# Conditioned block: bidirectional state-space, Fourier and pooling mixers, convolutional feed-forward

A Trainium2 kernel in Tile, and a series of changes to it. Each change is traced through the code, then its result is given.

The kernel normalises and modulates 1024 tokens and a 256-token context, and keeps each modulated operand as a high and a low F32R part, so that each product is formed from three matmuls. It projects channel blocks with `proj_feat` and runs other work between the matmuls through `mids`: decay matrices, state steps, chunk outputs, and the `ada_rows` calls that write parts of the conditioning vector to the DRAM scratch `adar`. The mixed features are multiplied by `w_out`, whose columns are gated by `g1b`, added to the scaled input, normalised, modulated again and passed to a convolutional feed-forward part. SBUF tiles share slots by tag (`q0` to `q15`, `X0` to `X3`, `EM0`, `EM1` and others), and PSUM has the two-bank tag A and the one-bank tag B. Tile orders the engines and DMAs by the accesses to each tile, and a new tile on a tag with `bufs=1` waits until the accesses to the earlier one are done.

## The inputs

The reference program's inputs, by name, type and shape:

~~~text
x: float32 [1, 1024, 1024]
c: float32 [1, 1024]
ctx: float32 [1, 256, 1024]
c_ctx: float32 [1024]
w_ada: float32 [1, 1024, 6144]
b_ada: float32 [1, 6144]
w_in: float32 [1, 1024, 2064]
ssd_conv_w: float32 [1, 3, 1024]
ssd_conv_b: float32 [1, 1024]
ssd_dt_bias: float32 [1, 2, 8]
ssd_a_log: float32 [1, 2, 8]
ssd_d: float32 [1, 8]
ssd_norm_w: float32 [1, 512]
fnet_w: float32 [1, 4, 64, 64]
pool_w: float32 [1, 4, 64, 64]
pool_scale: float32 [1, 256]
w_out: float32 [1, 1024, 1024]
ln1_g: float32 [1, 1024]
ln1_b: float32 [1, 1024]
ffn_w_up: float32 [1, 1024, 5632]
ffn_conv_w: float32 [1, 3, 3, 5632]
ffn_conv_b: float32 [1, 5632]
ffn_w_down: float32 [1, 2816, 1024]
ln2_g: float32 [1, 1024]
ln2_b: float32 [1, 1024]
~~~

## The kernel

This version passes the check below. Parts that the changes do not touch are left out, as marked.

~~~python
import math
from contextlib import ExitStack
import concourse.bass as bass
import concourse.tile as tile
from concourse import mybir
from concourse._compat import with_exitstack
F32 = mybir.dt.float32
F32R = mybir.dt.float32r
AF = mybir.ActivationFunctionType
ALU = mybir.AluOpType
PSUM = bass.MemoryType.PSUM
P = 128
D = 1024
T = 1024
NT = T // P
KD = D // P
NCTX = 256
DFF = 2816
NPAIR = DFF // P
ALPHA = 2.0 ** 0.25
EPS = 1e-6
def rev_ap(t, hi, n):
    a = t[:, hi : hi + 1]
    return bass.AP(a.tensor, a.offset, [list(a.ap[0]), [-1, n]])
# ... lines 25 to 30 left out
):
    nc = tc.nc
    V, S, G, TE = nc.vector, nc.scalar, nc.gpsimd, nc.tensor
    dbg = dbg or {}
    def dump(name, ap):
        if name in dbg:
            nc.sync.dma_start(dbg[name], ap)
# ... lines 38 to 40 left out
    cp = ctx.enter_context(tc.tile_pool(name="cp", bufs=1))
    hp = ctx.enter_context(tc.tile_pool(name="hp", bufs=1))
    ps = ctx.enter_context(tc.tile_pool(name="ps", bufs=1, space=PSUM))
    sm = ctx.enter_context(tc.tile_pool(name="sm", bufs=2))
    qp = ctx.enter_context(tc.tile_pool(name="qp", bufs=1))
    slx = ExitStack()
    sl = slx.enter_context(tc.tile_pool(name="sl", bufs=1))
    def psa(name):
        return ps.tile([P, 1024], F32, tag="A", name=name, bufs=2)
    def psb(name):
        return ps.tile([P, 512], F32, tag="B", name=name, bufs=4)
    def qt(tag, name, shape=(P, 1024), dt=F32):
        return qp.tile(list(shape), dt, tag=tag, name=name)
    rings = {"raw": ("wr0", "wr1"), "W": ("W0", "W1"), "EM": ("EM0", "EM1"), "wp": ("w0", "w1")}
    turn = {}
    def ring(key, name, shape=(P, 1024), dt=F32):
        i = turn[key] = turn.get(key, -1) + 1
        return qt(rings[key][i % len(rings[key])], name, shape, dt)
    def half(tag, name, shape=(P, 512), dt=F32):
        return sl.tile(list(shape), dt, tag=tag, name=name, bufs=2)
    mat = cp.tile([P, 4, P], F32, name="mat")
    nc.sync.dma_start(mat, k_mat)
    ident, tri_f, tri_b, ones = mat[:, 0, :], mat[:, 1, :], mat[:, 2, :], mat[:, 3, :]
    prow = qt("q15", "prow", [P, P])
    V.memset(prow, 0.0)
    r0 = 0
    for src in (c, c_ctx, ssd_conv_w, ssd_conv_b, ssd_norm_w, pool_scale, b_ada[:, 0:2048]):
        v = src
        while len(v.shape) > 1 and v.shape[0] == 1:
            v = v[0]
        v = v.rearrange("t (r q) -> (t r) q", q=P) if len(v.shape) == 2 else v.rearrange("(r q) -> r q", q=P)
        n = v.shape[0]
        nc.sync.dma_start(prow[r0 : r0 + n, :], v)
        r0 += n
    tp = psb("prow_t")
    TE.transpose(tp[:, :P], prow, ident)
    col = cp.tile([P, 70], F32, name="col")
    V.tensor_copy(col, tp[:, :70])
    V.tensor_scalar(col[:, 62:70], col[:, 62:70], 1.0, None, op0=ALU.add)
    sil = cp.tile([P, KD, 32], F32, tag="sil", name="sil")
# ... lines 81 to 83 left out
    def cw(tap, tl):
        return col[:, 16 + tap * 8 + tl : 17 + tap * 8 + tl]
    def cb(tl):
        return col[:, 40 + tl : 41 + tl]
    def htile(tag, name):
        return hp.tile([P, KD, 512], F32R, tag=tag, name=name)
    def newton(r, v, n, name):
        t = sm.tile([P, n], F32, tag=f"rt{n}", name=f"{name}_t")
        V.tensor_tensor(t, r, r, op=ALU.mult)
        V.tensor_tensor(t, t, v, op=ALU.mult)
        V.tensor_scalar(t, t, -0.5, 1.5, op0=ALU.mult, op1=ALU.add)
        q = sm.tile([P, n], F32, tag=f"rq{n}", name=f"{name}_q")
        V.tensor_tensor(q, r, t, op=ALU.mult)
        return q
    def rstd(var, n, name, scale=1.0):
        v = sm.tile([P, n], F32, tag=f"rv{n}", name=f"{name}_v")
        V.tensor_scalar(v, var, scale, EPS, op0=ALU.mult, op1=ALU.add)
        s = sm.tile([P, n], F32, tag=f"rs{n}", name=f"{name}_s")
        S.activation(s, v, AF.Sqrt)
        r = sm.tile([P, n], F32, tag=f"rr{n}", name=f"{name}_r")
        V.reciprocal(r, s)
        return newton(r, v, n, name)
    def ln_stats(srcs, name):
        n = len(srcs)
        mv = sm.tile([P, n, 2], F32, tag=f"bmv{n}", name=f"{name}_mv")
        for i, src in enumerate(srcs):
            st = sm.tile([P, 2, 6], F32, tag="bst", name=f"{name}_st{i}")
            for j in range(2):
                V.bn_stats(st[:, j, :], src[:, j * 512 : (j + 1) * 512])
            V.bn_aggr(mv[:, i, :], st)
        r = rstd(mv[:, :, 1], n, name)
        nmr = sm.tile([P, n], F32, tag=f"nmr{n}", name=f"{name}_nmr")
        V.scalar_tensor_tensor(nmr, mv[:, :, 0], -1.0, r, op0=ALU.mult, op1=ALU.mult)
        return mv[:, :, 0], r, nmr
    def modulate(xns, c0, c1, sc, sh, hi, lo, tmps, lo_eng, name):
        n = len(xns)
        w, kk = n * P, 4 // n
        for k0 in range(c0, c1, kk):
            pt = psb(f"{name}_{k0}")
            for k in range(kk):
                for i, xn in enumerate(xns):
                    TE.transpose(pt[:, k * w + i * P : k * w + i * P + P], xn[:, (k0 + k) * P : (k0 + k + 1) * P], ident)
            tmp = tmps()
            a = hi(k0, k0 + kk)
            for k in range(kk):
                src = pt[:, k * w : (k + 1) * w]
                S.activation(a[:, k, :], src, AF.Identity, bias=sh(k0 + k), scale=sc(k0 + k))
                V.tensor_scalar(tmp[:, k * w : k * w + w], src, sc(k0 + k), sh(k0 + k), op0=ALU.mult, op1=ALU.add)
            lo_eng().tensor_tensor(lo(k0, k0 + kk), tmp[:, 0:512].rearrange("p (k n) -> p k n", n=w), a.bitcast(F32),
                                   op=ALU.subtract)
    def cycle(*items):
        st = [-1]
        def nxt():
            st[0] += 1
            return items[st[0] % len(items)]
        return nxt
    def split(raw, hi, lo, eng=None):
        S.activation(hi, raw, AF.Identity)
        (eng or G).tensor_tensor(lo, raw, hi.bitcast(F32), op=ALU.subtract)
    ZW = 264
    def wraw(name):
        return ring("raw", name, [P, 4, ZW])
    wtags = cycle(("wh0", "wl0"), ("wh1", "wl1"))
    def wblock(c0, name, tags=None):
        raw = wraw(f"{name}_r")
        rv = raw[:].rearrange("p a b -> p (a b)")[:, 0:1024].rearrange("p (k n) -> p k n", n=P)
        nc.sync.dma_start(rv, w_in[:, c0 : c0 + P].rearrange("(k p) n -> p k n", p=P))
        th, tl = tags or wtags()
        wh, wl = qt(th, f"{name}_h", [P, KD, P], F32R), qt(tl, f"{name}_l", [P, KD, P], F32R)
        split(rv, wh[:], wl[:])
        return wh, wl
    def zload(j, q):
        raw = wraw(f"zb{j}{q}_r")
        rows = w_in[q * 512 : (q + 1) * 512, :].rearrange("(k p) n -> p k n", p=P)
        if j == 0:
            nc.sync.dma_start(raw[:, :, 0:16], rows[:, :, 1536:1552])
            nc.sync.dma_start(raw[:, :, 16:ZW], rows[:, :, 0:248])
        else:
            nc.sync.dma_start(raw, rows[:, :, 248:512])
        return raw
    def zsplit(j, q, raw, tags):
        wh, wl = qt(tags[0], f"zb{j}{q}_h", [P, 4, ZW], F32R), qt(tags[1], f"zb{j}{q}_l", [P, 4, ZW], F32R)
        split(raw[:], wh[:], wl[:])
        return wh, wl
    xr = {}
    def load_x(t):
        xr[t] = qt(f"q{t}", f"xr{t}")
        nc.sync.dma_start(xr[t], x[t * P : (t + 1) * P, :])
    wa = {}
    watag = cycle(*(f"q{i}" for i in range(8, 14)))
    def load_wa(hf, kk):
        wa[hf, kk] = qt(watag(), f"wa{hf}{kk}", [P, 2, 512])
        src = w_ada[kk * P : (kk + 1) * P, 0:2048].rearrange("p (s n) -> p s n", s=2)
        nc.sync.dma_start(wa[hf, kk], src[:, :, hf * 512 : hf * 512 + 512])
# ... lines 178 to 190 left out
    for q in range(2):
        zb[1, q] = zsplit(1, q, zr[q], (f"X{2 * q}", f"X{2 * q + 1}"))
    ctxr = [qt(f"q{14 + a}", f"ctxr{a}") for a in range(2)]
    for a in range(2):
        nc.sync.dma_start(ctxr[a], ctx_in[a * P : (a + 1) * P, :])
    hh = [htile("H0", "hh0"), htile("H1", "hh1")]
    hl = [htile("H2", "hl0"), htile("H3", "hl1")]
    ada1 = sl.tile([P, 2, 8, 2], F32, name="ada1")
    def ada_half(hf):
        pm = psb(f"pm{hf}")
        for kk in range(KD):
            for s in range(2):
                TE.matmul(pm[32 * s : 32 * s + 32, :], sil[:, kk, :], wa[hf, kk][:, s, :], start=kk == 0,
                          stop=kk == KD - 1)
        arow = half("xw", f"arow{hf}")
        V.tensor_copy(arow[0:64, :], pm[0:64, :])
        pcol = psb(f"pcol{hf}")
        for q in range(4):
            TE.transpose(pcol[:, q * 64 : q * 64 + 64], arow[0:64, q * P : q * P + P], ident[0:64, 0:64])
        f = slice(hf * 4, hf * 4 + 4)
        pcv = pcol[:, 0:256].rearrange("p (q s j) -> p s q j", s=2, j=32)
        bias = col[:, 54:70].rearrange("p (s f) -> p s f", s=2)[:, :, f]
        V.tensor_tensor(ada1[:, :, f, :], pcv[:, :, :, 0:2], bias.unsqueeze(3).broadcast_to([P, 2, 4, 2]), op=ALU.add)
    tmps = cycle(lambda: half("xw", "ht"), lambda: half("bc", "ht"))
    def latents(gi, c0, c1):
        modulate([xr[4 * gi + i] for i in range(4)], c0, c1, lambda k: ada1[:, 1, k, 0:1], lambda k: ada1[:, 0, k, 0:1],
                 lambda a, b: hh[gi][:, a:b, :], lambda a, b: hl[gi][:, a:b, :], lambda: tmps()(), cycle(G, V, G), f"h{gi}")
    def norm(dst, src, mu, r, nmr, i, eng):
        if eng is S:
            S.activation(dst, src, AF.Identity, bias=nmr[:, i : i + 1], scale=r[:, i : i + 1])
        else:
            eng.tensor_scalar(dst, src, mu[:, i : i + 1], r[:, i : i + 1], op0=ALU.subtract, op1=ALU.mult)
    st = ln_stats([xr[t] for t in range(4)], "ln1_0")
    for i in range(4):
        norm(xr[i], xr[i], *st, i, V)
    def d3(name):
        return sl.tile([P, 10, 16], F32, name=name)
    dtr = sl.tile([P, 10, 16], F32, tag="dtr", name="dtr")
    zs = nc.dram_tensor("z_scratch", [T, 512], F32, kind="Internal").ap()
    def dt_perm(ap):
        return ap.rearrange("p (d g h) -> p d g h", d=2, g=2)
    def dt_out(tl):
        return dtr[:, tl, :].rearrange("p (g d h) -> p d g h", d=2, g=2)
    def zmm(pt, j, t, k, first, last):
        wh, wl = zb[j, k // 4]
        ah = hh[t // 4][:, k, (t % 4) * P : (t % 4 + 1) * P]
        al = hl[t // 4][:, k, (t % 4) * P : (t % 4 + 1) * P]
        for i, (a, b) in enumerate(((ah, wh), (ah, wl), (al, wh))):
            TE.matmul(pt[:, j * 512 : j * 512 + ZW], a, b[:, k % 4, :], start=first and i == 0, stop=last and i == 2)
    def z_out(t, pt):
        V.tensor_copy(dt_out(t), dt_perm(pt[:, 0:16]))
        zst = ring("EM", f"zst{t}", [P, 512])
        S.activation(zst[:, 0:248], pt[:, 16:ZW], AF.Silu)
        S.activation(zst[:, 248:512], pt[:, 512 : 512 + ZW], AF.Silu)
        nc.sync.dma_start(zs[t * P : (t + 1) * P, :], zst)
    ada_half(0)
    latents(0, 0, 4)
    ada_half(1)
    latents(0, 4, 8)
    st = ln_stats([xr[t] for t in range(4, 8)], "ln1_1")
    for i in range(4):
        norm(xr[4 + i], xr[4 + i], *st, i, S if i % 2 else V)
    for t in range(4):
        pt = psa(f"pz{t}")
        for j in range(2):
            for k in range(KD):
                zmm(pt, j, t, k, k == 0, k == KD - 1)
        z_out(t, pt)
    latents(1, 0, 8)
    hch = [qt(f"q{8 + i}", f"hch{i}", [P, 4, NCTX], F32R) for i in range(2)]
    hcl = [qt(f"q{10 + i}", f"hcl{i}", [P, 4, NCTX], F32R) for i in range(2)]
    st = ln_stats([ctxr[0], ctxr[1]], "ln1_2")
    for i in range(2):
        norm(ctxr[i], ctxr[i], *st, i, S if i % 2 else V)
    adar = nc.dram_tensor("ada_scratch", [32, P], F32, kind="Internal").ap()
    aacc = {}
    ptags = [("W0", "W1", "q1", "q2", "q3")[i % 5] for i in range(10)]
    ptags += [("W0", "W1", "X0", "X1", "X2", "X3")[i % 6] for i in range(22)]
    def ada_piece(i):
        j, kk, q = i // 16, (i % 16) // 2, i % 2
        o = 2048 + j * 2048 + q * 1024
        if i % 16 < 2:
# ... lines 273 to 275 left out
        t = qt(ptags[i], f"wad{i}")
        nc.sync.dma_start(t, w_ada[kk * P : (kk + 1) * P, o : o + 1024])
        av = aacc[j, q][:]
        if i % 2:
            S.activation(t, t, AF.Identity, scale=sil[:, kk, 0:1])
            G.tensor_tensor(av, av, t, op=ALU.add)
        else:
            V.scalar_tensor_tensor(av, t, sil[:, kk, 0:1], av, op0=ALU.mult, op1=ALU.add)
    def ada_rows(j):
        pt = psb(f"pada{j}")
        arw = half("xw", f"arw{j}")
        for b in range(4):
            TE.matmul(pt[32 * b : 32 * b + 32, :], ones[:, 0:32], aacc[j, b // 2][:, (b % 2) * 512 : (b % 2) * 512 + 512],
                      start=True, stop=True)
        S.copy(arw, pt)
        for b in range(4):
            nc.sync.dma_start(adar[j * 16 + b * 4 : j * 16 + b * 4 + 4, :].rearrange("(o a) b -> o (a b)", o=1),
                              arw[32 * b : 32 * b + 1, :])
    npiece = [0]
    def pieces(n):
        for _ in range(n):
            if npiece[0] < 32:
                ada_piece(npiece[0])
                npiece[0] += 1
    for t in range(4, 8):
        pt = psa(f"pz{t}")
        for j in range(2):
            for k in range(KD):
                zmm(pt, j, t, k, k == 0, k == KD - 1)
        z_out(t, pt)
        pieces(2)
    wnext = wblock(512 + 4 * P, "wx4", ("q12", "q13"))
    modulate(ctxr, 0, 8, lambda k: ada1[:, 1, k, 1:2], lambda k: ada1[:, 0, k, 1:2],
             lambda a, b: hch[a // 4][:, a % 4 : a % 4 + b - a, :], lambda a, b: hcl[a // 4][:, a % 4 : a % 4 + b - a, :],
             lambda: tmps()(), cycle(G, V), "hc")
    def proj_feat(w, pt, mids=()):
        mids = list(mids)
        wh, wl = w
        for k in range(KD):
            for i, (a, b) in enumerate(((wh, hh), (wh, hl), (wl, hh))):
                for q in range(2):
                    TE.matmul(pt[:, q * 512 : q * 512 + 512], a[:, k, :], b[q][:, k, :],
                              start=k == 0 and i == 0, stop=k == KD - 1 and i == 2)
            if k % 2 == 1 and mids:
                for f in mids.pop(0):
                    f()
    def proj_ctx(whk, wlk, pt):
        i = 0
        for k in range(KD):
            ch_, cl_ = hch[k // 4][:, k % 4, :], hcl[k // 4][:, k % 4, :]
            for a, b in ((whk(k), ch_), (whk(k), cl_), (wlk(k), ch_)):
                TE.matmul(pt[:, 0:NCTX], a, b, start=i == 0, stop=i == 23)
                i += 1
    def dt_ctx():
        pt = psb("pdtc")
        proj_ctx(lambda k: zb[0, k // 4][0][:, k % 4, 0:P], lambda k: zb[0, k // 4][1][:, k % 4, 0:P], pt)
        dct = half("xw", "dct", [P, NCTX])
        V.tensor_copy(dct[0:16, :], pt[0:16, 0:NCTX])
        return dct
    par = sl.tile([P, 40], F32, name="par")
# ... lines 336 to 339 left out
    pe = sl.tile([P, 2, 17], F32, name="pe")
    nc.sync.dma_start(pe, k_pool)
    parp = sl.tile([P, 32], F32, name="parp")
# ... lines 343 to 345 left out
    def b10(ap):
        return ap.unsqueeze(1).broadcast_to([P, 10, 16])
    dtv, etot, ecs, ncs = (d3(n) for n in ("dtv", "etot", "ecs", "ncs"))
    nea = sl.tile([P, 16], F32, name="nea")
    wdec = sl.tile([P, 10, 16], F32, name="wdec")
    scr = nc.dram_tensor("cs_scratch", [P, P], F32, kind="Internal").ap()
    dts = {}
    def dsel(ap, d):
        return ap.rearrange("p (t d h) -> p t d h", d=2, h=4)[:, :, d, :]
    def dv(t, tl, d):
        return t[:, tl, :].rearrange("p (g d h) -> p g d h", g=2, d=2)[:, :, d, :]
# ... lines 357 to 400 left out
    def decay_c():
        csf = dts["cs"].rearrange("p t n -> p (t n)")
        pt = psb("pcsT")
        TE.transpose(pt[:, 0:P], csf[:, 0:128], ident)
        csT = half("xw", "csT", [P, P])
        V.tensor_copy(csT, pt[:, 0:P])
        nc.sync.dma_start(scr, csT)
    blocks = [("B", 4), ("C", 6), ("B", 5), ("C", 7), ("x", 0), ("x", 1), ("x", 2), ("x", 3)]
    bT, cT, btok, xtok = [None] * 2, [None] * 2, [None] * 2, [None] * 4
    btc = sl.tile([P, 2, 256], F32, name="btc")
    xtc = [None]
    def xch(ch):
        return xtok[ch // 2][:, ch % 2, :]
    def conv1d(pt, n, tl, acc):
        S.activation(acc[:, 0:n], pt[:, 0:n], AF.Identity, bias=cb(tl), scale=cw(1, tl))
        V.scalar_tensor_tensor(acc[:, 1:n], pt[:, 0 : n - 1], cw(0, tl), acc[:, 1:n], op0=ALU.mult, op1=ALU.add)
        V.scalar_tensor_tensor(acc[:, 0 : n - 1], pt[:, 1:n], cw(2, tl), acc[:, 0 : n - 1], op0=ALU.mult, op1=ALU.add)
        S.activation(acc[:, 0:n], acc[:, 0:n], AF.Silu)
    def block_a(bi, w, mids):
        kind, tl = blocks[bi]
        pt = psa(f"px{tl}")
        proj_feat(w, pt, mids)
        if kind == "B":
            dst = bT[tl - 4] = qt(f"q{tl - 4}", f"bT{tl}")
        elif kind == "C":
            dst = cT[tl - 6] = qt(f"q{tl - 4}", f"cT{tl}")
        else:
            dst = qt(f"q{6 + tl % 2}", f"cv{tl}")
        acc = None
        if kind != "C":
            ptc = psb(f"pc{tl}")
            proj_ctx(lambda k: w[0][:, k, :], lambda k: w[1][:, k, :], ptc)
        conv1d(pt, T, tl, dst)
        if kind != "C":
            acc = half("xw", f"cvc{tl}", [P, NCTX])
            conv1d(ptc, NCTX, tl, acc)
        return kind, tl, dst, acc
    def block_b(kind, tl, dst, acc):
        if kind == "C":
            return
        tt = psa(f"tt{tl}")
        for q in range(NT):
            TE.transpose(tt[:, q * P : (q + 1) * P], dst[:, q * P : (q + 1) * P], ident)
        if kind == "x":
            if tl == 0:
                xtok[:] = [qt(f"X{i}", f"xt{i}", [P, 2, 512]) for i in range(4)]
                xtc[0] = qt("q14", "xtc", [P, 2, 512])
            for q in range(4):
                (V.tensor_copy if q % 2 else S.copy)(xtok[q][:, :, tl * P : (tl + 1) * P],
                                                     tt[:, q * 256 : (q + 1) * 256].rearrange("p (a n) -> p a n", n=P))
        else:
            btok[tl - 4] = qt(f"q{tl}", f"btok{tl}", [P, NT, P])
            V.tensor_copy(btok[tl - 4], tt[:].rearrange("p (a n) -> p a n", n=P))
        tt = psb(f"ttc{tl}")
        for q in range(2):
            TE.transpose(tt[:, q * P : (q + 1) * P], acc[:, q * P : (q + 1) * P], ident)
        o = xtc[0][:, :, tl * P : (tl + 1) * P] if tl < 4 else btc[:, :, (tl - 4) * P : (tl - 3) * P]
        V.tensor_copy(o, tt[:, 0:256].rearrange("p (a n) -> p a n", n=P))
    t12 = mat[:, 1:3, :]
    ms = nc.dram_tensor("m_scratch", [NT, P, 1024], F32, kind="Internal").ap()
    def chunk_pre(ch, g):
        l = slice(ch * P, ch * P + P)
        pg = psb(f"pg{ch}{g}")
        TE.matmul(pg[:, 0:P], bT[g][:, l], cT[g][:, l], start=True, stop=True)
        eu = ring("EM", f"EU{ch}{g}", [P, 2, 4, P])
        E, U = eu[:, 0], eu[:, 1]
        gt = sl.tile([P, 2, P], F32, tag="gt", name=f"gt{ch}{g}")
        V.tensor_tensor(gt, pg[:, 0:P].unsqueeze(1).broadcast_to([P, 2, P]), t12, op=ALU.mult)
        f = g * 8
        V.tensor_tensor(U, gt[:, 0, :].unsqueeze(1).broadcast_to([P, 4, P]),
                        dtv[:, ch, f : f + 4].unsqueeze(2).broadcast_to([P, 4, P]), op=ALU.mult)
        for h in range(4):
            f, b = g * 8 + h, g * 8 + 4 + h
            if h % 2 == 0:
                bc = half("bc", f"bc{ch}{g}{h}", [P, 2, 2, P])
                r = scr[ch * 16 + f : ch * 16 + f + 1, :]
                nc.sync.dma_start(bc, bass.AP(r.tensor, r.offset, [[0, P], [4 * P, 2], [P, 2], [1, P]]))
                G.tensor_tensor(E[:, h : h + 2, :], bc[:, 0],
                                ncs[:, ch, f : f + 2].unsqueeze(2).broadcast_to([P, 2, P]), op=ALU.add)
            V.scalar_tensor_tensor(E[:, h, :], bc[:, 1, h % 2, :], ncs[:, ch, b : b + 1], E[:, h, :], op0=ALU.add,
                                   op1=ALU.min)
            V.scalar_tensor_tensor(U[:, h, :], gt[:, 1, :], dtv[:, ch, b : b + 1], U[:, h, :], op0=ALU.mult, op1=ALU.add)
        S.activation(E, E, AF.Exp)
        G.tensor_tensor(U, U, E, op=ALU.mult)
        nc.sync.dma_start(ms[ch][:, g * 512 : g * 512 + 512], U.rearrange("p a b -> p (a b)"))
    order = (4, 5, 6, 7, 3, 2, 1, 0)
    pres = [(ch, 0) for ch in order] + [(ch, 1) for ch in order]
    def pre(n):
        return [lambda a=pres.pop(0): chunk_pre(*a) for _ in range(min(n, len(pres)))]
    dct = [None]
    def dtc():
        dct[0] = dt_ctx()
    todo = {0: [[dtc], [], [], [lambda: decay_a(dct[0])]], 1: [[], [lambda: block_b(*prev)], [], [decay_b]],
            2: [[], [decay_c], [], []]}
    prev = None
    for bi in range(8):
        w = wnext
        if bi < 7:
            wnext = wblock(512 + blocks[bi + 1][1] * P, f"wx{blocks[bi + 1][1]}")
        else:
            wnext = wblock(1552, "wf0")
        mids = todo.get(bi) or [[], [lambda p=prev: block_b(*p)], pre(1), pre(2)]
        if bi in (1, 4):
            mids[3].append(lambda: ada_rows(bi // 4))
        prev = block_a(bi, w, mids)
        pieces((8, 6, 6, 32, 0, 0, 0, 0)[bi])
    ss = nc.dram_tensor("s_scratch", [NT, P, 2, 512], F32, kind="Internal").ap()
    def xweight(eng, src, tl, d, name):
        xw = half("xw", name, [P, 2, 256])
        eng.tensor_tensor(xw[:].rearrange("p g (h q) -> p g h q", q=64),
                          src.rearrange("p (g h q) -> p g h q", g=2, q=64),
                          dv(wdec, tl, d).unsqueeze(3).broadcast_to([P, 2, 4, 64]), op=ALU.mult)
        return xw
    stag = [cycle("q6", "q7"), cycle("q12", "q13")]
    state = [None, None]
    def init_state(d):
        pt = psb(f"pinit{d}")
        xw = [xweight(V if j else G, xtc[0][:, j, :], 8 + j, d, f"xwc{d}{j}") for j in range(2)]
        for g in range(2):
            for j in range(2):
                TE.matmul(pt[:, g * 256 : g * 256 + 256], btc[:, j, g * P : g * P + P], xw[j][:, g, :],
                          start=j == 0, stop=j == 1)
        state[d] = qt(stag[d](), f"st{d}_0", [P, 2, 256])
        S.copy(state[d], pt[:].rearrange("p (g n) -> p g n", g=2))
        nc.sync.dma_start(ss[7 * d][:, d, :], state[d][:].rearrange("p g n -> p (g n)"))
    def state_step(n, d):
        ch = 7 - n if d else n
        xw = xweight(G, xch(ch), ch, d, f"xw{d}_{ch}")
        pt = psb(f"pst{d}_{ch}")
        for g in range(2):
            TE.matmul(pt[:, g * 256 : g * 256 + 256], btok[g][:, ch, :], xw[:, g, :], start=True, stop=True)
# ... lines 532 to 538 left out
    def steps(n):
        return [lambda: state_step(n, 0), lambda: state_step(n, 1)]
    PQW = [None]
    def four_weights():
        pq = qt("q15", "PQW", [P, 768])
        G.memset(pq, 0.0)
        PQ = pq[:, 0:512].rearrange("p (j q n) -> p j q n", j=2, q=2)
# ... lines 546 to 563 left out
    def four_fold(j, f, tag):
        feo = qt(tag, f"feo{j}")
        fe, fo = feo[:, 0:512], feo[:, 512:1024]
        fu = qt("q9", f"fu{j}", [P, 512])
        S.copy(fu, f[:, 512:1024])
        r = rev_ap(fu, 511, 511)
        V.tensor_copy(fe[:, 0:1], f[:, 0:1])
        V.memset(fo[:, 0:1], 0.0)
        V.tensor_tensor(fe[:, 1:512], f[:, 1:512], r, op=ALU.add)
        V.tensor_tensor(fo[:, 1:512], f[:, 1:512], r, op=ALU.subtract)
        ex = sm.tile([P, 4], F32, tag="fex", name=f"fex{j}")
        V.tensor_copy(ex[:, 0:1], fu[:, 0:1])
        V.tensor_reduce(ex[:, 2:4], f[:].rearrange("p (n e) -> p e n", e=2), axis=mybir.AxisListType.X, op=ALU.add)
        V.tensor_tensor(ex[:, 1:2], ex[:, 2:3], ex[:, 3:4], op=ALU.subtract)
        return feo, ex
    fts = {}
    def four_chan(j, feo, ex):
        PQ = PQW[0][0]
# ... lines 582 to 593 left out
        yx = sm.tile([P, 3], F32, tag="fyx", name=f"fyx{j}")
# ... lines 595 to 607 left out
        def strided(ap, first, step, n):
            a = ap[:, first : first + 1]
            return bass.AP(a.tensor, a.offset, [list(a.ap[0]), [step, n]])
# ... lines 611 to 619 left out
    W = T + 32
    def proj_p(j, w, mids):
        pt = psa(f"pp{j}")
        proj_feat(w, pt, mids)
        t = qt(f"q{8 + j}", f"pT{j}", [P, W])
        G.memset(t[:, 0:16], 0.0)
        G.memset(t[:, T + 16 : W], 0.0)
        S.copy(t[:, 16 : T + 16], pt)
        return t
    def pool_sums(j, p):
        def wt(name):
            return ring("W", f"{name}_{j}", [P, W])
# ... lines 632 to 652 left out
    def pool_mix(j, p):
        pw = PQW[0][1]
        pt = psa(f"ppool{j}")
        for q in range(2):
            TE.matmul(pt[:, q * 512 : q * 512 + 512], pw[:, j, :], p[:, 16 + q * 512 : 528 + q * 512], start=True,
                      stop=True)
        S.activation(p[:, 0:T], pt, AF.Identity, scale=col[:, 52 + j : 53 + j])
    zzt = cycle(*(["bc"]))
    yT = [None] * 4
    ytag = {2: "q0", 3: "q12", 1: "q13", 0: "q7"}
    lastc = [None]
    loads = {}
    def chunk_load(ch):
        M = ring("EM", f"M{ch}", [P, 8, P])
        nc.sync.dma_start(M[:].rearrange("p a b -> p (a b)"), ms[ch])
        st = ring("S", f"S{ch}", [P, 2, 512])
        nc.sync.dma_start(st, ss[ch])
        zz = half("bc", f"z{ch}")
        nc.sync.dma_start(zz, zs[ch * P : (ch + 1) * P, :])
        loads[ch] = M, st, zz
    rings["S"] = ("q10", "q11")
    rings["t1"] = ("q4",)
    def chunk_y(ch):
        l = slice(ch * P, ch * P + P)
        xt = xch(ch)
        M, st, zz = loads[ch]
        y = half("xw", f"y{ch}")
        G.tensor_tensor(y[:].rearrange("p (h q) -> p h q", q=64), xt.rearrange("p (h q) -> p h q", q=64),
                        dcol.unsqueeze(2).broadcast_to([P, 8, 64]), op=ALU.mult)
        po = psa(f"po{ch}")
        for g in range(2):
            for d in range(2):
                TE.matmul(po[:, (g * 2 + d) * 256 : (g * 2 + d) * 256 + 256], cT[g][:, l],
                          st[:, d, g * 256 : g * 256 + 256], start=True, stop=True)
        pd = psb(f"pd{ch}")
        for i in range(8):
            TE.matmul(pd[:, i * 64 : i * 64 + 64], M[:, i, :], xt[:, i * 64 : i * 64 + 64], start=True, stop=True)
        t1 = ring("t1", f"t1_{ch}", [P, 2, 2, 256])
        V.tensor_tensor(t1[:].rearrange("p g d (h q) -> p (g d h) q", q=64), po[:].rearrange("p (a q) -> p a q", q=64),
                        ecs[:, ch, :].unsqueeze(2).broadcast_to([P, 16, 64]), op=ALU.mult)
        yv = y[:].rearrange("p (g n) -> p g n", g=2)
        V.tensor_tensor(y, y, pd, op=ALU.add)
        for d in range(2):
            G.tensor_tensor(yv, yv, t1[:, :, d, :], op=ALU.add)
        V.tensor_tensor(y, y, zz, op=ALU.mult)
        ssq = sm.tile([P, 2], F32, tag="ss", name=f"ss{ch}")
        for g in range(2):
            S.activation(zz[:, g * 256 : g * 256 + 256], y[:, g * 256 : g * 256 + 256], AF.Square,
                         accum_out=ssq[:, g : g + 1])
        v = sm.tile([P, 2], F32, tag="sv", name=f"sv{ch}")
        V.tensor_scalar(v, ssq, 1.0 / 256.0, EPS, op0=ALU.mult, op1=ALU.add)
        r = sm.tile([P, 2], F32, tag="sr", name=f"sr{ch}")
        S.activation(r, v, AF.Ln)
        S.activation(r, r, AF.Exp, scale=-0.5)
        r = newton(r, v, 2, f"ssn{ch}")
        V.tensor_tensor(yv, yv, r.unsqueeze(2).broadcast_to([P, 2, 256]), op=ALU.mult)
        return ch, y
    def chunk_out(ch, y):
        py = psb(f"pyt{ch}")
        for k in range(4):
            TE.transpose(py[:, k * P : k * P + P], y[:, k * P : k * P + P], ident)
        if yT[ch // 2] is None:
            yT[ch // 2] = qt(ytag[ch // 2], f"yT{ch // 2}", [P, 4, 256])
        V.tensor_tensor(yT[ch // 2][:, :, (ch % 2) * P : (ch % 2) * P + P], py[:].rearrange("p (k n) -> p k n", n=P),
                        col[:, 48:52].unsqueeze(2).broadcast_to([P, 4, P]), op=ALU.mult)
    def Y(i):
        def f():
            if i < NT:
                cur = chunk_y(order[i])
            if i > 0:
                chunk_out(*lastc[0])
            if i < NT:
                lastc[0] = cur
            if i + 2 < NT:
                chunk_load(order[i + 2])
        return f
    lnexp = nc.scalar.preload_act_table_set("natural_log_exp_and_others")
    tc.keep_in_program_order(lnexp)
    rest = pre(16)
    w, wnext = wnext, wblock(1552 + P, "wf1")
    pf = psa("pf0")
    proj_feat(w, pf, [rest[0:1], [lambda: block_b(*prev)], [lambda: init_state(0)], [lambda: init_state(1)] + rest[1:2]])
    f0 = four_fold(0, pf, "q14")
    w, wnext = wnext, wblock(1808, "wp0")
    pf = psa("pf1")
    proj_feat(w, pf, [steps(0) + rest[2:3], steps(1), steps(2) + rest[3:], steps(3)])
    chunk_load(order[0])
    f1 = four_fold(1, pf, "q1")
    w, wnext = wnext, wblock(1808 + P, "wp1")
    p0 = proj_p(0, w, [steps(4), steps(5), steps(6) + [four_weights], [Y(0)]])
    chunk_load(order[1])
    four_chan(0, *f0)
    pool_sums(0, p0)
    p1 = proj_p(1, wnext, [[Y(1)], [lambda: four_dft(0, f0[0])], [Y(2)], []])
    four_chan(1, *f1)
    Y(3)()
# ... lines 749 to 751 left out
    pool_mix(0, p0)
    Y(5)()
    Y(6)()
    pool_mix(1, p1)
    Y(7)()
    Y(8)()
    wotag = [("wh0", "wl0"), ("wh1", "wl1"), ("X2", "X3"), ("q6", "q15"), ("X0", "X1"), ("q4", "EM0"), ("q10", "q11"),
             ("q2", "q3")]
    KO = (4, 0, 1, 2, 3, 6, 5, 7)
    rings["wraw"] = ("wr0", "wr1", "W0", "W1")
    wo = {}
    g1b = qt("q5", "g1b")
    nc.sync.dma_start(g1b, adar[0:8, :].rearrange("a b -> (a b)").partition_broadcast(P))
    for i, k in enumerate(KO):
        raw = ring("wraw", f"wor{k}")
        nc.sync.dma_start(raw, w_out[k * P : (k + 1) * P, :])
        (G if i % 2 else V).tensor_tensor(raw, raw, g1b, op=ALU.mult)
        wo[k] = qt(wotag[i][0], f"woh{k}", dt=F32R), qt(wotag[i][1], f"wol{k}", dt=F32R)
        split(raw[:], wo[k][0][:], wo[k][1][:], V if i % 2 else G)
    yh, yl = [None, None], [None, None]
    leng = cycle(G, V)
    for q in (1, 0):
        yh[q], yl[q] = htile(f"H{q}", f"yh{q}"), htile(f"H{2 + q}", f"yl{q}")
        for pr in (2 * q, 2 * q + 1):
            s = slice((pr % 2) * 256, (pr % 2) * 256 + 256)
            split(yT[pr][:], yh[q][:, 0:4, s], yl[q][:, 0:4, s], leng())
        for i, yy in enumerate((f0[0], f1[0], p0, p1)):
            split(yy[:, q * 512 : q * 512 + 512], yh[q][:, 4 + i, :], yl[q][:, 4 + i, :], leng())
    for j in range(2):
        dump(f"yh{j}", yh[j][:].bitcast(F32)); dump(f"yl{j}", yl[j][:].bitcast(F32))
    slx.close()
    post = ctx.enter_context(tc.tile_pool(name="post", bufs=1, reuse_waits="tile"))
    lng = qt("EM1", "ln1g")
    nc.sync.dma_start(lng, ln1_g[0].partition_broadcast(P))
    lnb = post.tile([P, D], F32, tag="p1", name="ln1b")
    nc.sync.dma_start(lnb, ln1_b[0].partition_broadcast(P))
    a2r = post.tile([16, P], F32, tag="p2", name="a2r")
    nc.sync.dma_start(a2r, adar[8:24, :])
    xatag = ("q7", "q13", "q9", "q8", "q1", "q14", "q12", "q0")
    xa = [None] * NT
    xnc = cycle(lambda n: qt("W0", n), lambda n: qt("W1", n), lambda n: post.tile([P, D], F32, tag="p0", name=n))
    def out_mm(pt, t, k, first, last):
        q = t // 4
        a = yh[q][:, k, (t % 4) * P : (t % 4 + 1) * P]
        b = yl[q][:, k, (t % 4) * P : (t % 4 + 1) * P]
        for i, (u, v) in enumerate(((a, wo[k][0]), (a, wo[k][1]), (b, wo[k][0]))):
            for nb in range(2):
                TE.matmul(pt[:, nb * 512 : nb * 512 + 512], u, v[:, nb * 512 : nb * 512 + 512],
                          start=first and i == 0, stop=last and i == 2)
    def out_tiles(ts):
        for t in ts:
            xa[t] = qt(xatag[t], f"xa{t}")
            nc.sync.dma_start(xa[t], x[t * P : (t + 1) * P, :])
        pts = [psa(f"pout{t}") for t in ts]
        for i, k in enumerate(KO):
            for t, pt in zip(ts, pts):
                out_mm(pt, t, k, i == 0, i == KD - 1)
        for t, pt in zip(ts, pts):
            V.scalar_tensor_tensor(xa[t], xa[t], ALPHA, pt, op0=ALU.mult, op1=ALU.add)
    def post1(ts):
        st = ln_stats([xa[t] for t in ts], f"pn1_{ts[0]}")
        for i, t in enumerate(ts):
            norm(xa[t], xa[t], *st, i, S)
            G.tensor_tensor(xa[t], xa[t], lng, op=ALU.mult)
            (G if i == 0 else V).tensor_tensor(xa[t], xa[t], lnb, op=ALU.add)
        st = ln_stats([xa[t] for t in ts], f"ln2_{ts[0]}")
        xns = []
        for i, t in enumerate(ts):
            xn = xnc()(f"xn{t}")
            norm(xn, xa[t], *st, i, S)
            xns.append(xn)
        return xns
    h2h, h2l = [None, None], [None, None]
    rings["ht2"] = ("wr0", "wr1")
    def post2(ts, xns):
        q = ts[0] // 4
        if h2h[q] is None:
            h2h[q], h2l[q] = htile(f"H{q}", f"h2h{q}"), htile(f"H{2 + q}", f"h2l{q}")
        o = (min(ts) % 4) * P
        xs = [xn for _, xn in sorted(zip(ts, xns), key=lambda a: a[0])]
        modulate(xs, 0, 8, lambda k: ada2[:, 8 + k : 9 + k], lambda k: ada2[:, k : k + 1],
                 lambda a, b: h2h[q][:, a:b, o : o + 2 * P], lambda a, b: h2l[q][:, a:b, o : o + 2 * P],
                 lambda: ring("ht2", "h2t"), lambda: G, f"h2_{ts[0]}")
    out_tiles((7, 6))
    n76 = post1((7, 6))
    pt = psb("pa2")
    TE.transpose(pt[:, 0:16], a2r, ident[0:16, 0:16])
    ada2 = cp.tile([P, 16], F32, name="ada2")
    V.tensor_copy(ada2[:, 0:8], pt[:, 0:8])
    V.tensor_scalar(ada2[:, 8:16], pt[:, 8:16], 1.0, None, op0=ALU.add)
    out_tiles((5, 4))
    n54 = post1((5, 4))
    out_tiles((3,))
    post2((7, 6), n76)
    out_tiles((2,))
    n32 = post1((3, 2))
    post2((5, 4), n54)
    out_tiles((1, 0))
    n10 = post1((1, 0))
    post2((3, 2), n32)
    NCT = 2 * NPAIR
    chan = [(n // 2) + (n % 2) * NPAIR for n in range(NCT)]
    utags = cycle(("wh0", "wl0"), ("wh1", "wl1"))
    def up_weights(n):
        ct = chan[n]
        raw = ring("ht2", f"wur{ct}", [P, KD, P])
        nc.sync.dma_start(raw, w_up[:, ct * P : (ct + 1) * P].rearrange("(k p) n -> p k n", p=P))
        th, tl = utags()
        wh, wl = qt(th, f"wuh{ct}", [P, KD, P], F32R), qt(tl, f"wul{ct}", [P, KD, P], F32R)
        split(raw[:], wh[:], wl[:])
        return wh, wl
    cvtag = cycle("p0", "p1", "p2")
    def cvt(name, shape=(P, T)):
        return post.tile(list(shape), F32, tag=cvtag(), name=name)
    ffc = cp.tile([P, 440], F32, tag="sil", name="ffc")
    ffr = post.tile([110, 4, P], F32, tag="p2", name="ffr")
# ... lines 868 to 872 left out
    g2b = post.tile([P, D], F32, tag="p3", name="g2b")
# ... lines 874 to 911 left out
    def up_half(pt, w, q):
        for k in range(KD):
            for j, (a, b) in enumerate(((w[0], h2h), (w[0], h2l), (w[1], h2h))):
                TE.matmul(pt[:, q * 512 : q * 512 + 512], a[:, k, :], b[q][:, k, :],
                          start=k == 0 and j == 0, stop=k == KD - 1 and j == 2)
# ... lines 917 to 927 left out
    HOLD = NCT - 4
# ... lines 929 to 974 left out
    for u in queue:
# ... lines 976 to 982 left out
        else:
            sc = cvt(f"lnsc{t}")
            acc2 = sm.tile([P, 2], F32, tag="lnacc", name=f"lnacc{t}")
            S.activation(sc, z, AF.Identity, accum_out=acc2[:, 0:1])
            nmu = sm.tile([P, 1], F32, tag="nmu", name=f"nmu{t}")
# ... lines 988 to 990 left out
            nmr = sm.tile([P, 1], F32, tag="nmr1", name=f"nmr{t}")
# ... lines 992 to 1025 left out
_INS = ["x", "c", "ctx", "c_ctx", "w_ada", "b_ada", "w_in", "ssd_conv_w", "ssd_conv_b", "ssd_dt_bias", "ssd_a_log",
        "ssd_d", "ssd_norm_w", "fnet_w", "pool_w", "pool_scale", "w_out", "ln1_g", "ln1_b", "ffn_w_up", "ffn_conv_w",
        "ffn_conv_b", "ffn_w_down", "ln2_g", "ln2_b"]
_CONSTS = ["k_mat", "k_dft", "k_c64", "k_pool"]
_OUTS = [((1, T, D), "float32")]
def kernel(**inputs):
# ... lines 1032 to 1039 left out
    for name in _INS + _CONSTS:
        a = _np.ascontiguousarray(cst[name] if name in cst else inputs[name])
        arrays[f"in_{name}_dram"] = a
        args.append(nc.dram_tensor(f"in_{name}_dram", a.shape, _mybir.dt.from_np(a.dtype), kind="ExternalInput").ap())
    for i, (shape, dtype) in enumerate(_OUTS):
        dt = _mybir.dt.from_np(_np.dtype(dtype))
        args.append(nc.dram_tensor(f"out_{i}_dram", shape, dt, kind="ExternalOutput").ap())
# ... lines 1047 to 1052 left out
~~~

## The check

Each version is built for the chip and then run in the instruction-level simulator with its race detector on. The run must end, and the outputs must be finite and agree with the reference within bounds. A version can fail by a data race (a PSUM bank conflict among them), a semaphore race, a deadlock, NaN or inf, wrong values, a read of memory that it has not written, or a refusal by the build. The simulator fills memory that was never written with NaN and refuses most reads of bytes that still belong to an earlier tile. Tile gives a tile its slot at its first write; tiles of one tag take their slots in the order in which the code first writes them, while other ready work may be reordered; a deadlock over slots is found when the kernel is built.

## Change 1, to the kernel above

~~~diff
--- before.py
+++ after.py
@@ -475,10 +475,10 @@
                 bc = half("bc", f"bc{ch}{g}{h}", [P, 2, 2, P])
                 r = scr[ch * 16 + f : ch * 16 + f + 1, :]
                 nc.sync.dma_start(bc, bass.AP(r.tensor, r.offset, [[0, P], [4 * P, 2], [P, 2], [1, P]]))
-                G.tensor_tensor(E[:, h : h + 2, :], bc[:, 0],
-                                ncs[:, ch, f : f + 2].unsqueeze(2).broadcast_to([P, 2, P]), op=ALU.add)
+            S.activation(E[:, h, :], bc[:, 0, h % 2, :], AF.Identity, bias=ncs[:, ch, f : f + 1])
             V.scalar_tensor_tensor(E[:, h, :], bc[:, 1, h % 2, :], ncs[:, ch, b : b + 1], E[:, h, :], op0=ALU.add,
                                    op1=ALU.min)
+            S.activation(U[:, h, :], gt[:, 0, :], AF.Identity, scale=dtv[:, ch, f : f + 1])
             V.scalar_tensor_tensor(U[:, h, :], gt[:, 1, :], dtv[:, ch, b : b + 1], U[:, h, :], op0=ALU.mult, op1=ALU.add)
         S.activation(E, E, AF.Exp)
         G.tensor_tensor(U, U, E, op=ALU.mult)
@@ -499,11 +499,12 @@
             wnext = wblock(512 + blocks[bi + 1][1] * P, f"wx{blocks[bi + 1][1]}")
         else:
             wnext = wblock(1552, "wf0")
+        if bi > 0:
+            pieces(5 if bi < 7 else 32)
         mids = todo.get(bi) or [[], [lambda p=prev: block_b(*p)], pre(1), pre(2)]
-        if bi in (1, 4):
-            mids[3].append(lambda: ada_rows(bi // 4))
+        if bi == 4:
+            mids[3].append(lambda: ada_rows(0))
         prev = block_a(bi, w, mids)
-        pieces((8, 6, 6, 32, 0, 0, 0, 0)[bi])
     ss = nc.dram_tensor("s_scratch", [NT, P, 2, 512], F32, kind="Internal").ap()
     def xweight(eng, src, tl, d, name):
         xw = half("xw", name, [P, 2, 256])
~~~

The change fills `E` and `U` per head with `S.activation` in `chunk_pre`, issues `pieces` before `block_a` in smaller groups, and alters which `ada_rows` calls the loop makes. Two things are to be checked: whether the `ada_piece` tiles on `q2`, `q3` and `X0` to `X3` precede `cT` and `xtok` there, and whether every row of `adar` loaded later has been written by an `ada_rows` call.

Eight pieces are issued beside the `z_out` calls. From `bi` 1 on, the loop then issues up to five before each `block_a`: 8 to 12 at `bi` 1, and so on up to 28 to 31 at `bi` 5. By `ptags`, pieces 8 and 9 are the last on `q2` and `q3`, and `cT` takes those tags in `block_a` at `bi` 1 and 3, after them. `xtok` takes `X0` to `X3` when `block_b` handles block 4, inside the `mids` of `bi` 5, after piece 31. The first place holds.

`ada_rows(j)` writes four groups of four rows, from `j * 16` to `j * 16 + 15`. The diff removes `mids[3].append(lambda: ada_rows(bi // 4))`, which passed 1 at `bi` 4, and the loop's one call is now `ada_rows(0)`, for rows 0 to 15. `g1b` loads rows 0 to 7, which are written.

`nc.sync.dma_start(a2r, adar[8:24, :])` also loads rows 16 to 23, which the loop no longer writes. The simulator holds NaN there. These rows would become the scales `ada2[:, 8:16]`.

Verdict: it produces NaN or inf.

Result: the version produced NaN or inf.

~~~text
NonfiniteError: ada_scratch has 1024 nan elements, 50%
~~~

## Change 2, to the kernel above

~~~diff
--- before.py
+++ after.py
@@ -760,7 +760,7 @@
     KO = (4, 0, 1, 2, 3, 6, 5, 7)
     rings["wraw"] = ("wr0", "wr1", "W0", "W1")
     wo = {}
-    g1b = qt("q5", "g1b")
+    g1b = qt("EM0", "g1b")
     nc.sync.dma_start(g1b, adar[0:8, :].rearrange("a b -> (a b)").partition_broadcast(P))
     for i, k in enumerate(KO):
         raw = ring("wraw", f"wor{k}")
~~~

The change moves `g1b` from the tag `q5` to the tag `EM0` and leaves `wotag` as it was. Two things are to be checked: whether the last `M` tile on `EM0` has been read before `g1b` is loaded there, and whether every multiplication by `g1b` can run before `wol6`, which `wotag` also places on `EM0`, is first written.

Each `chunk_y` reads its `M` in the eight matmuls into `pd`. The last `chunk_y`, for `order[7]`, runs in `Y(7)()`, and `Y(8)()` only calls `chunk_out`. Both stand before the load of `g1b`, and no read of an `M` tile depends on `g1b`. The slot `EM0` therefore comes free, and the load waits until it does.

`wotag[5]` is `("q4", "EM0")` and `KO[5]` is 6, so `wol6` is first written by `split` at `i` 5. The multiplications at `i` 6 and 7 stand later in the code and still read `g1b`, so `wol6` has to wait for them.

Their `raw` tiles come from four tags in turn: `wor5` follows `wor1` on `W0`, and `wor7` follows `wor2` on `W1`. Those two are released by splits into `X2`, `X3`, `q6` and `q15`. `wor6` stays on `wr1`, which the loop does not take again. Both multiplications thus become ready without `wol6` and may be placed ahead of its write. No circle forms.

Verdict: it passes the check.

Result: the version passed the check.

## Change 3, to the kernel above

~~~diff
--- before.py
+++ after.py
@@ -755,7 +755,7 @@
     pool_mix(1, p1)
     Y(7)()
     Y(8)()
-    wotag = [("wh0", "wl0"), ("wh1", "wl1"), ("X2", "X3"), ("q6", "q15"), ("X0", "X1"), ("q4", "EM0"), ("q10", "q11"),
+    wotag = [("wh0", "wl0"), ("wh1", "wl1"), ("X2", "X3"), ("q6", "q15"), ("q4", "q5"), ("X0", "X1"), ("q10", "q11"),
              ("q2", "q3")]
     KO = (4, 0, 1, 2, 3, 6, 5, 7)
     rings["wraw"] = ("wr0", "wr1", "W0", "W1")
~~~

The change reorders `wotag`, so that `woh3` and `wol3` take `q4` and `q5`, `woh6` and `wol6` take `X0` and `X1`, and `EM0` is no longer used there. Two things are to be checked: whether every multiplication by `g1b` on `q5` can run before `wol3` is first written, and whether the last reads of `xtok` on `X0` and `X1` precede `woh6` and `wol6`.

`KO[4]` is 3, so `wol3` takes `q5` and is first written by `split` at `i` 4, while the multiplications at `i` 5, 6 and 7 still have to read `g1b` there. `wol3` waits for those three. Their `raw` tiles are `wor6` on `wr1` after `wor0`, `wor5` on `W0` after `wor1`, and `wor7` on `W1` after `wor2`.

`wor0`, `wor1` and `wor2` are released by splits into `wh1`, `wl1`, `X2`, `X3`, `q6` and `q15`, none of which is `q5`. `wor3` waits on `wr0`, which the loop does not take again. The three multiplications become ready without `wol3` and may be placed before it, after which `g1b` is released.

`xtok[0]` on `X0` holds chunks 0 and 1, and `xtok[1]` on `X1` holds chunks 2 and 3. The state steps that read them end with `steps(6)`. In `order`, chunk 2 is entry 5 and chunk 0 is entry 7, so `chunk_y` last reads `X1` in `Y(5)()` and `X0` in `Y(7)()`. Both calls precede the loop that writes `woh6` and `wol6`, and neither needs them.

Verdict: it passes the check.

Result: the version passed the check.
